# A change to a kernel

A Trainium2 kernel in Tile for eight cores. Each change is traced through the code before it is run; then its result is given, and at the end why.

## The inputs

From the reference program:

~~~python
D_MODEL = 2048
BATCH = 1
SEQ = 256
DEPTH = 1
CHUNK = 64
H_A = 8
DK_A = 128
DV_A = 128
D_A = H_A * DK_A
H_B = 8
DH_B = 128
D_B = H_B * DH_B
N_PAST_CHUNKS = 8
BAND = N_PAST_CHUNKS + 1
REL_FUTURE = CHUNK - 1
REL_PAST = 2 * CHUNK - 1
N_REL = REL_FUTURE + REL_PAST + 1
D_FF = -(-8 * D_MODEL // (3 * 256)) * 256
N_IN = 4 * D_A + 3 * D_B + 2 * D_MODEL
EPS = 1e-6
N_MIXERS = 3
EXPAND = 2
D_INNER = EXPAND * D_MODEL
CHUNK_2 = 128
A_GROUPS = 8
A_GROUP_DIM = D_INNER // A_GROUPS
B_GROUPS = 8
B_GROUP_DIM = D_INNER // B_GROUPS
POOL_WINDOWS = (2, 4, 8, 16)
C_GROUPS = len(POOL_WINDOWS)
C_GROUP_DIM = D_INNER // C_GROUPS
_drawn_inputs = setup_float32
def setup_float32(seed=0):
    out = dict(first_inputs(seed))
    for name, value in second_inputs(seed + 1).items():
        if name != "x":
            out[name + "_2"] = value
    return out
def setup_float32(seed=0):
    import zlib
    import numpy as np
    out = dict(_drawn_inputs(seed))
    spreads = {}
    factors = {'b_gate': 8.0,
     'norm_mix': 5.113,
     'norm_ffn': 15.246,
     'hgrn_lb_logits': 2.679,
     'hgrn_out_gain': 7.382,
     'q_gain': 8.0,
     'k_gain': 8.0,
     'rel_bias': 22.373,
     'a_v_gain_2': 59.624,
     'a_norm_2': 8.0,
     'a_b_s_2': 8.0}
    for name, (base, spread) in spreads.items():
        noise = np.random.default_rng([zlib.crc32(name.encode()), seed]).standard_normal(out[name].shape)
        drawn = base * np.exp(spread * noise) if base else spread * noise
        out[name] = __import__('jax').numpy.asarray(drawn.astype(out[name].dtype))
    for name, factor in factors.items():
        out[name] = (out[name] * factor).astype(out[name].dtype)
    return out
def setup_inputs():
    return {k: jnp.asarray(v).astype(jnp.bfloat16) for k, v in setup_float32(0).items()}
~~~

## The kernel

This version passes the check below. Parts that the changes do not touch are left out, as marked.

~~~python
from contextlib import ExitStack
import numpy as np
import concourse.bass as bass
from concourse import mybir
BF = mybir.dt.bfloat16
F32 = mybir.dt.float32
AF = mybir.ActivationFunctionType
OP = mybir.AluOpType
AX = mybir.AxisListType
ALL = ("core_a", "core_b", "hbm")
EPS = 1e-6
D = 2048
NL = 8
def input_shard_spec():
    return {
        "b_gate": (None, None),
        "norm_ffn": (None, ALL),
        "hgrn_lb_logits": (None, ALL),
        "hgrn_out_gain": (None, ALL),
        "rel_bias": (None, ALL, None),
        "w_proj_a": (None, None, ALL),
        "w_proj_b": (None, None, ALL),
        "w_out": (None, None, ALL),
        "w_ffn_out": (None, ALL, None),
        "a_norm_2": (None, ALL),
        "a_v_gain_2": (None, ALL),
# ... lines 27 to 31 left out
def kernel(tc, ins, outs):
    nc = tc.nc
    groups = [list(range(8))]
    V, S, T, G = nc.vector, nc.scalar, nc.tensor, nc.gpsimd
    pid = nc.sync.partition_id()
    ET = mybir.EngineType
    with ExitStack() as es0:
        def pool(name, bufs=1, kind="sb", **kw):
            f = {"sb": tc.sbuf_pool, "ps": tc.psum_pool}[kind]
            return es0.enter_context(f(name=name, bufs=bufs, **kw))
        cp = pool("const")
        wp = pool("wring", 20)
        b4p = pool("b4", 3)
        dstp = pool("dst")
        ap = pool("act")
        mp = pool("tmp", 2)
        dp = es0.enter_context(tc.tile_pool(name="dram", bufs=1, space=bass.MemoryType.DRAM))
# ... lines 49 to 52 left out
        es0.enter_context(tc.manual_schedule(engines={ET.PE, ET.SP, ET.Activation, ET.DVE, ET.Pool}))
        def shaped(v, shape):
            if len(shape) == 2:
                return v.rearrange("p (a b) -> p a b", a=shape[0])
            if len(shape) == 3:
                return v.rearrange("p (a b c) -> p a b c", a=shape[0], b=shape[1])
            return v
        def b4(name, shape=(8, 256)):
            t = b4p.tile([128, 2064], BF, name=name, tag="b4")
            return shaped(t[:, 0:int(np.prod(shape))], shape)
        def accA():
            return accpA.tile([128, 512], F32, name="accA", tag="accA")
        def accB():
            return accpB.tile([128, 512], F32, name="accB", tag="accB")
        turn = [0]
        def acc():
            turn[0] += 1
            return accA() if turn[0] % 2 else accB()
        def acc2():
            return accp2.tile([128, 512], F32, name="acc2", tag="acc2")
        def tpf():
            return tpp.tile([128, 512], F32, name="tpf", tag="tp")
        def tpb():
            return tpp.tile([128, 1024], BF, name="tpb", tag="tp")
        dst = [dstp.tile([128, 2064], BF, name=f"dst{i}") for i in range(6)]
        vall = [dstp.tile([128, 8, 2], BF, name=f"vall{h}") for h in range(2)]
        def dview(i, shape):
            return shaped(dst[i][:, 0:int(np.prod(shape))], shape)
        cc = es0.enter_context(tc.collective(replica_groups=groups, shared_outs=[d[:] for d in dst + vall], sems=16))
        cursor = [0]
        def exchange(dst_, src, a2a=False):
            sem = cc.sems[cursor[0]]
            cursor[0] += 1
            if a2a:
                n = cc.remote_dma_broadcast_einops(dst_, src, remote_sem=sem, rearrange="R p S f -> S p R f")
            else:
                n = cc.remote_dma_broadcast_einops(dst_, src, remote_sem=sem, repeat="R p f -> S p R f")
            cc.wait_inc(sem, n, acquire=[dst_])
        pending, issued = [], []
        DEPTH = 3
        def gate(ins_):
            pending.append(ins_)
        def dep(d, on):
            tc.add_manual_dep(d.ins, on.ins.name,
                              mybir.DependencyInfo(mybir.DependencyClass.Sync, mybir.DependencyReason.DATA),
                              reason="order")
        def wdma(limit=True, **kw):
            d = nc.sync.dma_start(**kw)
            while pending:
                dep(d, pending.pop())
            return d
        def wtile(shape):
            t = wp.tile([128, 2048], BF, name="w", tag="w")
            return shaped(t[:, 0:int(np.prod(shape))], shape)
        def slot(ds):
            issued.append(ds)
        gm16 = cp.tile([16, 128], BF, name="gm16")
        S.dma_start(out=gm16[:], in_=ins["norm_mix"][0, :].rearrange("(j p) -> j p", p=128))
        x_sb = []
        for h in range(2):
            t = b4(f"x{h}", (D,))
            n = 4 if h == 0 else 2
            for i in range(n):
                sl = slice(i * D // n, (i + 1) * D // n)
                wdma(out=t[:, sl], in_=ins["x"][0, h * 128:(h + 1) * 128, sl])
            x_sb.append(t)
        w_in = ins["w_in"][0, :, :].rearrange("(j p) (s c) -> p j s c", p=128, c=1024)
        wA, wB, wG = [], [], []
        w_g = ins["w_in"][0, :, 7168:11264].rearrange("(j p) (s c) -> p j s c", p=128, c=2048)
        def load_wG(q):
            t = wtile((4, 2, 256))
            for sgm in range(2):
                d = wdma(out=t[:, :, sgm, :], in_=w_g[:, q * 4:q * 4 + 4, sgm, bass.ds(pid * 256, 256)])
            slot(d)
            wG.append(t)
        for q in range(4):
            t = wtile((4, 3, 128))
            for sgm in range(3):
                wdma(out=t[:, :, sgm, :], in_=w_in[:, q * 4:q * 4 + 4, sgm, bass.ds(pid * 128, 128)])
            wA.append(t)
            if q % 2 == 1:
                load_wG(q // 2)
        I32 = mybir.dt.int32
        cst = cp.tile([128, 19 * 128], BF, name="cst")
        ident = cst[:, 0:128]
        anti = cst[:, 128:256]
        suf = cst[:, 256:384]
# ... lines 140 to 143 left out
        identf = cp.tile([128, 128], F32, name="identf")
        ident2 = cp.tile([128, 128], BF, name="ident2")
        tI = mp.tile([128, 128], I32, name="tI", bufs=1)
        pI = mp.tile([128, 128], I32, name="pI", bufs=1)
        dF = mp.tile([128, 128], F32, name="dF", bufs=1)
        sF = mp.tile([128, 128], F32, name="sF", bufs=1)
        xF = mp.tile([128, 128], F32, name="xF", bufs=1)
        wz = cp.tile([128, 512], BF, name="wz")
# ... lines 152 to 157 left out
        def bc_load(ap_, n, name):
            t = cp.tile([128, n], BF, name=name)
            G.dma_start(out=t[:], in_=ap_.partition_broadcast(128))
            return t
        def col_load(ap_, k, name):
            t = cp.tile([128, k], BF, name=name)
            with nc.allow_non_contiguous_dma("small"):
                G.dma_start(out=t[:], in_=ap_.rearrange("(j p) -> p j", p=128))
            f = cp.tile([128, k], F32, name=name + "f")
            return f, t
        lgt = bc_load(ins["hgrn_lb_logits"][:, :].rearrange("a b -> (a b)"), 256, "lgt")
        ext = dp.tile([1, 512], BF, name="ext")
# ... lines 170 to 176 left out
        G.iota(dF[:], pattern=[[1, 128]], base=0, channel_multiplier=-1, allow_small_or_imprecise_dtypes=True)
        G.iota(sF[:], pattern=[[1, 128]], base=-127, channel_multiplier=1, allow_small_or_imprecise_dtypes=True)
        tb = mp.tile([128, 8, 128], BF, name="tb", tag="t2d")[:, 0:7, :]
        G.memset(tb, 0.0)
# ... lines 181 to 183 left out
        nhalf = cp.tile([128, 2], F32, name="nhalf")
        G.memset(nhalf[:], -0.5)
        epst = cp.tile([128, 1], F32, name="epst")
        G.memset(epst[:], EPS)
        onesf = cp.tile([128, 128], F32, name="onesf")
        G.memset(onesf[:], 1.0)
        one1 = cp.tile([128, 1], F32, name="one1")
        G.memset(one1[:], 1.0)
        onesb = cp.tile([128, 1], BF, name="onesb")
        G.memset(onesb[:], 1.0)
        gout = bc_load(ins["hgrn_out_gain"][0, :], 128, "gout")
        qg, qgb = col_load(ins["q_gain"][0, :], 1, "qg")
        kg, kgb = col_load(ins["k_gain"][0, :], 1, "kg")
        brev = cp.tile([128, 256], BF, name="brev")
        e_ap = ext[0:1, 0:256]
        G.dma_start(out=brev[:], in_=bass.AP(tensor=e_ap.tensor, offset=e_ap.offset, ap=[[1, 128], [1, 256]]))
        for q in range(4):
            t = wtile((4, 3, 128))
            for sgm in range(3):
                wdma(out=t[:, :, sgm, :], in_=w_in[:, q * 4:q * 4 + 4, 4 + sgm, bass.ds(pid * 128, 128)])
            wB.append(t)
        wS = wtile((16, 128))
        for q in range(2):
            wdma(out=wS[:, q * 8:q * 8 + 8, :], in_=w_in[:, q * 8:q * 8 + 8, 3, bass.ds(pid * 128, 128)])
        bgt = cp.tile([128, 4], BF, name="bgt")
        with nc.allow_non_contiguous_dma("small"):
            for sgm in range(2):
                wdma(out=bgt[:, 2 * sgm:2 * sgm + 2],
                     in_=ins["b_gate"][0, bass.ds(pid * 256 + sgm * 2048, 256)].rearrange("(j p) -> p j", p=128))
        for q in range(2, 4):
            load_wG(q)
        def limited(d):
            if len(issued) >= DEPTH:
                dep(d, issued[-DEPTH])
        xm = ap.tile([128, 2, 256], BF, name="xm")
        wdma(out=xm[:], in_=ins["x"][0, :, bass.ds(pid * 256, 256)].rearrange("(h p) c -> p h c", p=128))
        wP = []
        for nm in ("w_proj_a", "w_proj_b"):
            t = wtile((8, 256))
            d = wdma(out=t, in_=ins[nm][0, :, :].rearrange("(j p) c -> p j c", p=128))
            limited(d)
            slot(d)
            wP.append(t)
        vgain = cp.tile([128, 512], BF, name="vgain")
        fnorm = cp.tile([128, 256], BF, name="fnorm")
        ws = cp.tile([128, 128], BF, name="ws")
        ganb = cp.tile([128, 2], BF, name="ganb")
        gan = cp.tile([128, 2], F32, name="gan")
        bsb = cp.tile([128, 1], BF, name="bsb")
        bs = cp.tile([128, 1], F32, name="bs")
        def load_late():
            with nc.allow_non_contiguous_dma("small"):
                wdma(out=ganb[:], in_=ins["a_norm_2"][0, :].rearrange("(j p) -> p j", p=128))
                wdma(out=bsb[:], in_=ins["a_b_s_2"][0, 0, :].rearrange("(j p) -> p j", p=128))
            wdma(out=ws[:], in_=ins["a_w_s_2"][0, 0, :, :])
            wdma(out=vgain[:], in_=ins["a_v_gain_2"][0, :].partition_broadcast(128))
            wdma(out=fnorm[:], in_=ins["final_norm_2"][:].partition_broadcast(128))
        wO, wf, wFO, wAI, wAO = [], [], {}, {}, []
        def load_wO(qs_):
            for q in qs_:
                t = wtile((8, 256))
                d = wdma(out=t, in_=ins["w_out"][0, q * 1024:(q + 1) * 1024, :].rearrange("(j p) c -> p j c", p=128))
                limited(d)
                slot(d)
                wO.append(t)
        w_f = ins["w_ffn_in"][0, :, :].rearrange("(j p) (g c) -> p j g c", p=128, g=2)
        FK = (128, 128, 128, 128, 128, 64)
        def load_wf(pc, qs_, gs_=(0, 1)):
            if len(wf) <= pc:
                wf.append([])
            n, nj = (256, 4) if pc == 0 else (448, 2)
            for q in qs_:
                if gs_[0] == 0:
                    wf[pc].append(wtile((nj, 2, n)))
                t = wf[pc][q]
                for g in gs_:
                    d = wdma(out=t[:, :, g, :], in_=w_f[:, q * nj:q * nj + nj, g, bass.ds(pid * 704 + pc * 256, n)])
                    if g == 0:
                        limited(d)
                if gs_[-1] == 1:
                    slot(d)
        def load_FO(ks_):
            for k in ks_:
                t = wtile((2048,))
                d = wdma(out=t[0:FK[k], :], in_=ins["w_ffn_out"][0, k * 128:k * 128 + FK[k], :])
                limited(d)
                slot(d)
                wFO[k] = t
        w_a = ins["a_w_in_2"][0, :, :].rearrange("(j p) (s c) -> p j s c", p=128, c=4096)
        def load_AI(sgm, qs_=range(4)):
            wAI.setdefault(sgm, [])
            for q in qs_:
                t = wtile((4, 512))
                d = wdma(out=t, in_=w_a[:, q * 4:q * 4 + 4, sgm, bass.ds(pid * 512, 512)])
                limited(d)
                slot(d)
                wAI[sgm].append(t)
        def load_AO():
            for k in range(4):
                t = wtile((2048,))
                d = wdma(out=t, in_=ins["a_w_out_2"][0, k * 128:(k + 1) * 128, :])
                limited(d)
                slot(d)
                wAO.append(t)
        def rsqrt(out, mean):
            G.tensor_scalar(out, mean, EPS, None, op0=OP.add)
            G.tensor_tensor(out, out, nhalf[:, 0:out.shape[1]], op=OP.pow)
        def rsqrt_act(out, mean):
            S.activation(out, mean, AF.Ln, bias=epst[:])
            S.activation(out, out, AF.Exp, scale=-0.5)
        def hilo(out, src):
            V.tensor_copy(out[:, 0:1], src)
            V.tensor_tensor(out[:, 1:2], src, out[:, 0:1], op=OP.subtract)
        wps = accB()
        def warm0(n):
            for _ in range(n):
                T.matmul(wps[:], lhsT=wz[:, 0:128], rhs=wz[:], start=True, stop=True)
        S.preload_act_table_set("natural_log_exp_and_others")
        hT = ap.tile([128, 16, 256], BF, name="hT")
        gmixf = cp.tile([128, 16], F32, name="gmixf")
        warm0(5)
        ps = tpb()
        T.transpose(ps[:, 0:16], gm16[:], ident[0:16, 0:16])
        V.tensor_copy(gmixf[:], ps[:, 0:16])
        rx, hrx, rxs, nrx = [], [], [], []
        for h in range(2):
            for j4 in range(4):
                ps = tpb()
                for jj in range(4):
                    j = j4 * 4 + jj
                    T.transpose(ps[:, jj * 128:(jj + 1) * 128], x_sb[h][:, j * 128:(j + 1) * 128], ident)
                warm0(1)
                V.tensor_tensor(hT[:, j4 * 4:j4 * 4 + 4, h * 128:(h + 1) * 128],
# ... lines 317 to 319 left out
            ss = mp.tile([128, 1], F32, name="ssx")
            S.activation(junk, x_sb[h], AF.Square, scale=D ** -0.5, accum_out=ss[:])
            r = cp.tile([128, 1], F32, name=f"rx{h}")
            rsqrt_act(r[:], ss[:])
            rx.append(r)
        lb = cp.tile([128, 128], F32, name="lb")
        omlh = cp.tile([128, 128], F32, name="omlh")
        mx = mp.tile([128, 128], F32, name="lbm", bufs=1)
        e01 = mp.tile([128, 2, 128], F32, name="e01", bufs=1)
        V.tensor_tensor(mx[:], lgt[:, 0:128], lgt[:, 128:256], op=OP.max)
        for i in range(2):
            V.tensor_tensor(e01[:, i, :], lgt[:, i * 128:(i + 1) * 128], mx[:], op=OP.subtract)
        S.activation(e01[:], e01[:], AF.Exp)
        S.preload_act_table_set("silu_and_others")
        V.tensor_tensor(mx[:], e01[:, 0, :], e01[:, 1, :], op=OP.add)
        V.reciprocal(mx[:], mx[:])
        V.tensor_tensor(lb[:], e01[:, 0, :], mx[:], op=OP.mult)
# ... lines 337 to 339 left out
        for h in range(2):
            a = cp.tile([128, 1], F32, name=f"hrx{h}")
            b = cp.tile([128, 1], F32, name=f"rxs{h}")
            V.tensor_scalar(a[:], rx[h][:], 0.5, None, op0=OP.mult)
            V.tensor_scalar(b[:], rx[h][:], 128.0 ** -0.5, None, op0=OP.mult)
            nrx.append(cp.tile([128, 1], F32, name=f"nrx{h}"))
# ... lines 346 to 355 left out
        V.tensor_copy(mask3[:, 0, :], tb[:, 0, :])
        V.tensor_tensor(mask3[:, 1:7, :], tb[:, 1:7, :], tb[:, 0:6, :], op=OP.subtract)
        V.tensor_copy(mask3[:, 7, :], ident)
        V.tensor_scalar(anti, sF[:], 0.0, None, op0=OP.is_equal)
        V.tensor_scalar(identf[:], xF[:], 0.0, None, op0=OP.is_equal)
# ... lines 361 to 363 left out
        qkg = cp.tile([128, 1], F32, name="qkg")
# ... lines 365 to 367 left out
        dg = mp.tile([128, 2, 128], F32, name="dg", bufs=1)
        for h in range(2):
            G.tensor_scalar(dg[:, h, :], identf[:], rx[h][:], None, op0=OP.mult)
        def proj_q(pss, w, n, q):
            for h in range(2):
                for jj in range(4):
                    j = q * 4 + jj
                    T.matmul(pss[h][:, 0:n], lhsT=hT[:, j, h * 128:(h + 1) * 128], rhs=w[q][:, jj, :, :],
                             start=(j == 0), stop=(j == 15))
        gps = [acc2(), acc2()]
        def gates(q, jr=range(4)):
            for jj in jr:
                j = q * 4 + jj
                for i in range(4):
                    T.matmul(gps[i // 2][:, (i % 2) * 256:(i % 2) * 256 + 256],
                             lhsT=wG[q][:, jj, i // 2, (i % 2) * 128:(i % 2) * 128 + 128],
                             rhs=hT[:, j, :], start=(j == 0 and i % 2 == 0), stop=(j == 15), skip_group_check=True)
# ... lines 385 to 390 left out
        th = mp.tile([128, 2, 128], F32, name="th0", tag="u1")
        f = mp.tile([128, 2, 128], F32, name="f", tag="u1")
        lf = mp.tile([128, 2, 128], F32, name="lf", tag="u2")
        lh = mp.tile([128, 2, 2, 128], BF, name="lh", tag="u3")
        kk = mp.tile([128, 2, 128], BF, name="kk", bufs=1)
        qs = mp.tile([128, 2, 128], BF, name="qs", bufs=1)
        gs = mp.tile([128, 2, 128], F32, name="gs", tag="u2")
        vv = mp.tile([128, 2, 128], BF, name="vv", bufs=1)
# ... lines 399 to 414 left out
        kqT = mp.tile([128, 2, 2, 128], BF, name="kqT", tag="u3")
        ps = tpb()
# ... lines 417 to 420 left out
        E = [mp.tile([128, NL, 128], BF, name="E", tag="t2a") for _ in range(2)]
        qt = [mp.tile([128, NL, 128], BF, name="qt", tag="t2b") for _ in range(2)]
        kt = [mp.tile([128, NL, 128], BF, name="kt", tag="t2c") for _ in range(2)]
        sc = [mp.tile([128, NL * 128], BF, name="sc", tag="t2d") for _ in range(2)]
        def decay(h, b2):
            sl = slice(b2 * 512, (b2 + 1) * 512)
            dps = accA()
            T.matmul(dps[:], lhsT=lh[:, 0, h, :], rhs=lev[:, sl], start=True, stop=False)
            T.matmul(dps[:], lhsT=lh[:, 1, h, :], rhs=lev[:, sl], start=False, stop=True)
            S.activation(E[h][:, b2 * 4:b2 * 4 + 4, :], dps[:].rearrange("p (a b) -> p a b", a=4), AF.Exp)
            lo, hi = b2 * 4, b2 * 4 + 4
            kh = min(hi, 7)
            V.tensor_tensor(kt[h][:, lo:kh, :], E[h][:, lo:kh, :],
                            kqT[:, h, 0:1, :].to_broadcast([128, kh - lo, 128]), op=OP.mult)
            V.tensor_tensor(qt[h][:, lo:hi, :], E[h][:, lo:hi, :],
                            kqT[:, h, 1:2, :].to_broadcast([128, hi - lo, 128]), op=OP.mult)
        def scores(h, b2):
            sl = slice(b2 * 512, (b2 + 1) * 512)
            sps = accA()
            for l in range(b2 * 4, b2 * 4 + 4):
                o = sps[:, (l - b2 * 4) * 128:(l - b2 * 4 + 1) * 128]
                if l < 7:
                    T.matmul(o, lhsT=kt[h][:, l, :], rhs=qt[h][:, l, :], start=True, stop=True)
                else:
                    T.matmul(o, lhsT=kqT[:, h, 0, :], rhs=kqT[:, h, 1, :], start=True, stop=True)
            V.tensor_tensor(sc[h][:, sl], sps[:], mask[:, sl], op=OP.mult)
        st = cp.tile([128, 128], BF, name="state")
        ya = mp.tile([128, 2, 128], BF, name="ya", bufs=1)
        ops = []
        def hgrn_o(h):
            if h == 0:
                ob = accA()
                ops.extend([ob[:, 0:128], ob[:, 128:256]])
            o = ops[h]
            if h == 1:
                T.matmul(o, lhsT=qt[1][:, 7, :], rhs=st[:], start=True, stop=False)
            for l in range(8):
                T.matmul(o, lhsT=sc[h][:, l * 128:(l + 1) * 128], rhs=vv[:, h, :], start=(h == 0 and l == 0), stop=(l == 7))
        sso = mp.tile([128, 2], F32, name="sso", bufs=1)
        def hgrn_sq(h):
            jk = mp.tile([128, 128], BF, name="jk")
            S.activation(jk[:], ops[h], AF.Square, scale=128.0 ** -0.5, accum_out=sso[:, h:h + 1])
# ... lines 463 to 465 left out
        ps = tpf()
        rbc = cp.tile([128, 256], F32, name="rbc")
# ... lines 468 to 472 left out
        sp = tpf()
        T.matmul(sp[:, 0:128], lhsT=suf, rhs=lh[:, 0, 0, :], start=True, stop=False)
        T.matmul(sp[:, 0:128], lhsT=suf, rhs=lh[:, 1, 0, :], start=False, stop=True)
        esf = mp.tile([128, 128], BF, name="es", bufs=1)
        S.activation(esf[:], sp[:, 0:128], AF.Exp)
        ks = mp.tile([128, 128], BF, name="ks", bufs=1)
# ... lines 479 to 486 left out
        ssq = mp.tile([128, 2, 2], F32, name="ssqk", bufs=1)
        qk = [mp.tile([128, 2, 128], F32, name="qk", tag="u4") for _ in range(2)]
        vb = [cp.tile([128, 128], BF, name=f"vb{h}") for h in range(2)]
        for h in range(2):
            for i in range(2):
                jk = mp.tile([128, 128], BF, name="jk")
# ... lines 493 to 512 left out
        kTs = cp.tile([128, 256], F32, name="kTs")
        qT = [mp.tile([128, 128], F32, name="qT") for _ in range(2)]
        sg = mp.tile([128, 2, 128], F32, name="sg", tag="u1")
# ... lines 516 to 518 left out
        bg2 = cp.tile([128, 4], F32, name="bg2")
# ... lines 520 to 531 left out
        P = [mp.tile([128, 256], BF, name="P") for _ in range(2)]
        sm = [mp.tile([128, 1], F32, name="sm") for _ in range(2)]
        for h in range(2):
# ... lines 535 to 540 left out
            nm = mp.tile([128, 1], F32, name="nm")
# ... lines 542 to 551 left out
        PT = mp.tile([128, 3, 128], BF, name="PT", bufs=1)
        ps = tpb()
# ... lines 554 to 559 left out
        def y_send(y, name, di):
            msg = ap.tile([128, 2, 128], BF, name=name)
            ps = tpb()
            for h in range(2):
                T.transpose(ps[:, h * 128:(h + 1) * 128], y[:, h, :], ident)
            e = V.tensor_copy(msg[:], ps[:, 0:256].rearrange("p (a b) -> p a b", a=2))
            d = dview(di, (8, 2, 128))
            exchange(d.rearrange("p r a b -> p r (a b)"), msg[:].rearrange("p a b -> p (a b)"))
            return d, e
        gates(2, jr=range(3, 4))
        yb = mp.tile([128, 2, 128], BF, name="yb", bufs=1)
        yaall, _ = y_send(ya, "yamsg", 0)
        op_ = tpf()
        T.matmul(op_[:, 0:128], lhsT=PT[:, 0, :], rhs=vb[0][:], start=True, stop=True)
        T.matmul(op_[:, 128:256], lhsT=PT[:, 1, :], rhs=vb[0][:], start=True, stop=False)
        T.matmul(op_[:, 128:256], lhsT=PT[:, 2, :], rhs=vb[1][:], start=False, stop=True)
        for h in range(2):
            V.tensor_scalar(yb[:, h, :], op_[:, h * 128:(h + 1) * 128], sm[h][:], None, op0=OP.mult)
# ... lines 578 to 584 left out
        gT = ap.tile([128, 4, 256], F32, name="gT")
        S.preload_act_table_set("silu_and_others")
        for i in range(4):
            V.tensor_tensor(gT[:, i, :], gps[i // 2][:, (i % 2) * 256:(i % 2) * 256 + 256], rbc[:], op=OP.mult)
            S.activation(gT[:, i, :], gT[:, i, :], AF.Tanh, bias=bg2[:, i:i + 1], scale=0.5)
        mall, xall, x2all = [None] * 2, [None] * 2, [None] * 2
        mmsg = [ap.tile([128, 2, 128], BF, name=f"mmsg{h}") for h in range(2)]
        x1 = [ap.tile([128, 2, 128], F32, name=f"x1T{h}") for h in range(2)]
        xmsg = [ap.tile([128, 258], BF, name=f"xmsg{h}") for h in range(2)]
        ymsg2 = [ap.tile([128, 258], BF, name=f"ymsgb{h}") for h in range(2)]
        x2 = [ap.tile([128, 2, 128], F32, name=f"x2T{h}") for h in range(2)]
        mA = [mp.tile([128, 2, 128], F32, name="mrg", tag="u4") for _ in range(2)]
        mps = [None, None]
        def mergeA(h, blks=(0, 1)):
            hs = slice(h * 128, (h + 1) * 128)
            if blks[0] == 0:
                mps[h] = acc()
            ps = mps[h]
            for blk in blks:
                for r in range(8):
                    T.matmul(ps[:, blk * 128:(blk + 1) * 128], lhsT=wP[0][:, r, blk * 128:(blk + 1) * 128],
                             rhs=yaall[:, r, h, :], start=(r == 0), stop=(r == 7))
            if blks[-1] == 1:
                V.scalar_tensor_tensor(mA[h][:], gT[:, 0:2, hs], 1.0, ps[:, 0:256].rearrange("p (a b) -> p a b", a=2),
                                       op0=OP.add, op1=OP.mult)
        def mergeB(h):
            hs = slice(h * 128, (h + 1) * 128)
            for blk in range(2):
                ps = acc()
# ... lines 614 to 616 left out
                m = mp.tile([128, 128], F32, name="mb")
                V.scalar_tensor_tensor(m[:], gT[:, 2 + blk, hs], 1.0, ps[:, 0:128], op0=OP.add, op1=OP.mult)
                e = V.tensor_tensor(mmsg[h][:, blk, :], m[:], mA[h][:, blk, :], op=OP.add)
            mall[h] = dview(2 + h, (8, 2, 128))
            exchange(mall[h].rearrange("p r a b -> p r (a b)"), mmsg[h][:].rearrange("p a b -> p (a b)"))
            return e
        def warm(n):
            ps = acc()
            for _ in range(n):
                T.matmul(ps[:], lhsT=ident, rhs=lev[:, 0:512], start=True, stop=True)
        mergeA(0)
        mergeA(1, (0,))
# ... lines 629 to 634 left out
        def send_x(h, msg, src, gain, sq, dst_, di):
            if src is not None:
                V.tensor_tensor(msg[h][:, 0:256].rearrange("p (a b) -> p a b", a=2), src,
                                gain[:].unsqueeze(2).to_broadcast([128, 2, 128]), op=OP.mult)
            sp = tpf()
            for blk in range(2):
                T.matmul(sp[:, 0:1], lhsT=sq[:, blk, :], rhs=onesb[:], start=(blk == 0), stop=(blk == 1))
            V.tensor_copy(msg[h][:, 256:257], sp[:, 0:1])
            e = V.tensor_tensor(msg[h][:, 257:258], sp[:, 0:1], msg[h][:, 256:257], op=OP.subtract)
            dst_[h] = dview(di, (8, 258))
            exchange(dst_[h], msg[h][:])
            return e
        hgain = cp.tile([128, 2], F32, name="hgain")
        V.tensor_scalar(hgain[:], gffn[:], 0.5, None, op0=OP.mult)
        def outp(h, mid=None):
            pss = [acc(), acc()]
            sq = mp.tile([128, 2, 128], BF, name="sq")
            for blk in range(2):
                o = pss[blk][:, 0:128]
                T.matmul(o, lhsT=xm[:, h, blk * 128:(blk + 1) * 128], rhs=ident2[:], start=True, stop=False)
                for j in range(16):
                    T.matmul(o, lhsT=wO[j // 8][:, j % 8, blk * 128:(blk + 1) * 128],
                             rhs=mall[h][:, j // 2, j % 2, :], start=False, stop=(j == 15))
                    if mid and blk == 0 and j == 4:
                        mid()
                S.activation(sq[:, blk, :], o, AF.Square, scale=0.5 * D ** -0.5)
                V.tensor_scalar(xmsg[h][:, blk * 128:(blk + 1) * 128], o, hgain[:, blk:blk + 1], None, op0=OP.mult)
            return sq, pss
        def outp_fin(h, pss):
            for blk in range(2):
                V.tensor_scalar(x1[h][:, blk, :], pss[blk][:, 0:128], 0.5, None, op0=OP.mult)
        warm(2)
        sq0, ps0 = outp(0)
        def mid_x():
            gate(send_x(0, xmsg, None, gffn, sq0, xall, 4))
            load_wf(0, (3,))
            outp_fin(0, ps0)
# ... lines 672 to 677 left out
        load_wf(1, range(8))
        load_FO((5, 0, 1, 2, 3, 4))
        load_late()
        load_AI(1)
        def rstd_all(src, name, act=False):
            s_ = mp.tile([128, 1], F32, name=name + "s")
            V.tensor_reduce(s_[:], src[:, :, 256:258], axis=AX.XY, op=OP.add)
            r = mp.tile([128, 1], F32, name=name)
            (rsqrt_act if act else rsqrt)(r[:], s_[:])
            return r
        part, rcv, sqs = [None] * 2, [None] * 2, [None] * 2
        actT = [ap.tile([128, 6, 128], BF, name=f"actT{h}") for h in range(2)]
        rff = [None, None]
        def xT(src, h, j):
            return src[h][:, j // 2, (j % 2) * 128:(j % 2) * 128 + 128]
        def ffn_a(h):
            rff[h] = rstd_all(xall[h], "r1")
            ps = acc()
            for j in range(16):
                T.matmul(ps[:], lhsT=xT(xall, h, j), rhs=wf[0][j // 4][:, j % 4, :, :], start=(j == 0), stop=(j == 15))
            return ffn_act(h, ps[:, 0:256], ps[:, 256:512], 256)
        def ffn_b(h, p2, js):
            for j in js:
                for g in range(2):
                    T.matmul(p2[g][:, 0:448], lhsT=xT(xall, h, j), rhs=wf[1][j // 2][:, j % 2, g, :],
                             start=(j == 0), stop=(j == 15))
        def ffn_act(h, pg, pu, n):
            sl = mp.tile([128, 448], F32, name="sil", tag="t2a")
            S.activation(sl[:, 0:n], pg, AF.Silu, scale=rff[h][:])
            act = mp.tile([128, 448], BF, name="actf")
            V.scalar_tensor_tensor(act[:, 0:n], pu, rff[h][:], sl[:, 0:n], op0=OP.mult, op1=OP.mult)
            return act
        def ffn_t(h, pc, act):
            n = 256 if pc == 0 else 448
            ps = tpb()
            for i in range(0, n, 128):
                c = min(128, n - i)
                T.transpose(ps[0:c, i:i + 128], act[:, i:i + c], ident)
            if pc == 0:
                V.tensor_copy(actT[h][:, 0:2, :], ps[:, 0:256].rearrange("p (a b) -> p a b", a=2))
            else:
                V.tensor_copy(actT[h][:, 2:5, :], ps[:, 0:384].rearrange("p (a b) -> p a b", a=3))
                V.tensor_copy(actT[h][0:64, 5, :], ps[0:64, 384:512])
        def evac(dst_, g, ps):
            o = dst_[:, 2 * g:2 * g + 2, :].rearrange("p a b -> p (a b)")
            if g == 3:
                S.activation(o[:, 0:224], ps[:, 0:224], AF.Copy)
                return V.tensor_copy(o[:, 224:512], ps[:, 224:512])
            if g % 2 == 0:
                S.activation(o, ps[:], AF.Copy)
                return None
            return V.tensor_copy(o, ps[:])
        def ffn_out(h, act2, mid=None, mid2=None):
            part[h] = b4(f"part{h}")
            rcv[h] = dview(h, (8, 256))
            pss = [acc() for _ in range(4)]
            def mm(g, ks_):
                for k in ks_:
                    T.matmul(pss[g][:], lhsT=actT[h][0:FK[k], k, :], rhs=wFO[k][0:FK[k], g * 512:(g + 1) * 512],
                             start=(k == 0), stop=(k == 4))
            for g in range(4):
                mm(g, (0, 1))
            if act2 is not None:
                ffn_t(h, 1, act2)
            if mid:
                mid()
            for g in range(4):
                mm(g, (5,))
            for g in (0, 1, 2):
                mm(g, (2, 3, 4))
                evac(part[h], g, pss[g])
                if mid2 and g == 0:
                    mid2()
            mm(3, (2, 3, 4))
            e = evac(part[h], 3, pss[3])
            exchange(rcv[h], part[h], a2a=True)
            return e
        def x2_sum(h):
            ps = tpf()
            for blk in range(2):
                for r in range(8):
                    T.matmul(ps[:, blk * 128:(blk + 1) * 128], lhsT=rcv[h][:, r, blk * 128:(blk + 1) * 128], rhs=ident,
                             start=(r == 0), stop=(r == 7))
            V.tensor_tensor(x2[h][:], ps[:, 0:256].rearrange("p (a b) -> p a b", a=2), x1[h][:], op=OP.add)
            sq = mp.tile([128, 2, 128], BF, name="sq")
            S.activation(sq[:], x2[h][:], AF.Square, scale=D ** -0.5)
            sqs[h] = sq
        part2, rcv2 = [None] * 2, [None] * 2
        vmsg = [ap.tile([128, 2], BF, name=f"vmsg{h}") for h in range(2)]
        ygT = [ap.tile([128, 4, 128], BF, name=f"ygT{h}") for h in range(2)]
        ra, hra, vps, us, vst = [None] * 2, [None] * 2, [None] * 2, [None] * 2, [None] * 2
        def a_rstd(h):
            ra[h] = rstd_all(x2all[h], "r2")
            hra[h] = mp.tile([128, 1], F32, name="hr2")
            V.tensor_scalar(hra[h][:], ra[h][:], 0.5, None, op0=OP.mult)
        def aproj(ps, h, sgm, qs_):
            for q in qs_:
                for jj in range(4):
                    j = q * 4 + jj
                    T.matmul(ps[:], lhsT=x2all[h][:, j // 2, (j % 2) * 128:(j % 2) * 128 + 128],
                             rhs=wAI[sgm][q][:, jj, :], start=(j == 0), stop=(j == 15))
        def v_fin(h, pv):
            v_ = mp.tile([128, 512], F32, name="gv", tag="t2a")
            S.activation(v_[:], pv[:], AF.Gelu_apprx_tanh, scale=ra[h][:])
            jk = mp.tile([128, 512], BF, name="jkv", bufs=1)
            vss = mp.tile([128, 1], F32, name="vss")
            S.activation(jk[:], v_[:], AF.Square, scale=4096.0 ** -0.5, accum_out=vss[:])
            hilo(vmsg[h][:], vss[:])
            exchange(vall[h][:], vmsg[h][:])
            vp = mp.tile([128, 512], BF, name="vp", tag="u2")
            V.tensor_tensor(vp[:], v_[:], vgain[:], op=OP.mult)
            vps[h] = vp
        def u_fin(h, pu):
            u = mp.tile([128, 512], F32, name="u", tag="t2b")
            S.activation(u[:], pu[:], AF.Gelu_apprx_tanh, scale=ra[h][:])
            us[h] = u
        def g_fin(h, pg):
            t_ = mp.tile([128, 512], F32, name="th", tag="t2c")
            S.activation(t_[:], pg[:], AF.Tanh, scale=hra[h][:])
            V.scalar_tensor_tensor(t_[:], t_[:], 1.0, pg[:], op0=OP.add, op1=OP.mult)
            V.scalar_tensor_tensor(us[h][:], t_[:], hra[h][:], us[h][:], op0=OP.mult, op1=OP.mult)
        def v_rstd(h):
            vs = mp.tile([128, 1], F32, name="vs")
            V.tensor_reduce(vs[:], vall[h][:], axis=AX.XY, op=OP.add)
            rsqrt(vs[:], vs[:])
            wss = mp.tile([128, 128], BF, name="wss")
            V.tensor_scalar(wss[:], wsT[:], vs[:], None, op0=OP.mult)
            vst[h] = wss
        def mix(h):
            psv = acc2()
            T.matmul(psv[:], lhsT=vst[h][:], rhs=vps[h][:], start=True, stop=True)
            return psv
        def y_fin(h, psv):
            y = mp.tile([128, 512], BF, name="yg", tag="u3")
            V.scalar_tensor_tensor(y[:], psv[:], bs[:], us[h][:], op0=OP.add, op1=OP.mult)
            return y
        def a_t(h, y):
            ps = tpb()
            for i in range(4):
                T.transpose(ps[:, i * 128:(i + 1) * 128], y[:, i * 128:(i + 1) * 128], ident)
            V.tensor_copy(ygT[h][:], ps[:, 0:512].rearrange("p (a b) -> p a b", a=4))
        def a_out(h, mid=None):
            part2[h] = b4(f"part2{h}")
            rcv2[h] = dview(2 + h, (8, 256))
            for g in range(4):
                ps = acc()
                for k in range(4):
                    T.matmul(ps[:], lhsT=ygT[h][:, k, :], rhs=wAO[k][:, g * 512:(g + 1) * 512], start=(k == 0), stop=(k == 3))
                if mid and g == 2:
                    mid()
                evac(part2[h], g, ps)
            exchange(rcv2[h], part2[h], a2a=True)
        fmsg = [ap.tile([128, 258], BF, name=f"fmsg{h}") for h in range(2)]
        fall, fps = [None, None], [None, None]
        def fin_pre(h, bank):
            fps[h] = [bank(), bank()]
            for blk in range(2):
                T.matmul(fps[h][blk][:, 0:128], lhsT=x2[h][:, blk, :], rhs=identf[:], start=True, stop=False)
        def fin_sum(h):
            fss = mp.tile([128, 2], F32, name="fss")
            for blk in range(2):
                o = fps[h][blk][:, 0:128]
                for r in range(8):
                    T.matmul(o, lhsT=ident, rhs=rcv2[h][:, r, blk * 128:(blk + 1) * 128], start=False, stop=(r == 7))
                jk = mp.tile([128, 128], BF, name="jkf")
                S.activation(jk[:], o, AF.Square, scale=D ** -0.5, accum_out=fss[:, blk:blk + 1])
                if blk == 0:
                    V.tensor_tensor(fmsg[h][:, 0:128], o, fnorm[:, 0:128], op=OP.mult)
            V.tensor_tensor(fmsg[h][:, 128:256], fps[h][1][:, 0:128], fnorm[:, 128:256], op=OP.mult)
            V.tensor_tensor(fmsg[h][:, 256:257], fss[:, 0:1], fss[:, 1:2], op=OP.add)
            V.scalar_tensor_tensor(fmsg[h][:, 257:258], fss[:, 0:1], fss[:, 1:2], fmsg[h][:, 256:257],
                                   op0=OP.add, op1=OP.subtract)
            fall[h] = dview(h, (8, 258))
            exchange(fall[h], fmsg[h][:])
        def fin_out(h):
            r = rstd_all(fall[h], "rf", act=True)
            o = b4(f"o{h}")
            for lo, hi, act in ((6, 8, True), (0, 2, False), (2, 4, False), (4, 6, False)):
                oc = o[:, lo:hi, :]
                if act:
                    S.activation(oc, fall[h][:, lo:hi, 0:256], AF.Copy, scale=r[:])
                else:
                    V.tensor_scalar(oc, fall[h][:, lo:hi, 0:256], r[:], None, op0=OP.mult)
                q = nc.scalar if act else nc.sync
                q.dma_start(out=outs[0][0, h * 128:(h + 1) * 128, lo * 256:hi * 256], in_=oc.rearrange("p a b -> p (a b)"))
        a0 = ffn_a(0)
        b0 = ffn_a(1)
# ... lines 865 to 876 left out
        def mid():
            V.tensor_copy(gan[:], ganb[:])
            V.tensor_copy(bs[:], bsb[:])
            x2_sum(0)
        def mid2():
            gated.append(send_x(0, ymsg2, x2[0][:], gan, sqs[0], x2all, 4))
# ... lines 883 to 890 left out
        wsT = cp.tile([128, 128], F32, name="wsT")
        ps = tpb()
        T.transpose(ps[:, 0:128], ws[:], ident)
        V.tensor_copy(wsT[:], ps[:, 0:128])
        a_rstd(0)
# ... lines 896 to 898 left out
        aproj(pv, 0, 1, range(3, 4))
        pu = acc2()
        aproj(pu, 0, 0, range(1))
        e = send_x(1, ymsg2, x2[1][:], gan, sqs[1], x2all, 5)
        gate(e)
        load_AI(2, range(1, 4))
        load_AO()
        v_fin(0, pv)
        aproj(pu, 0, 0, range(1, 4))
        u_fin(0, pu)
        v_rstd(0)
        a_rstd(1)
# ... lines 911 to 913 left out
        v_fin(1, pv)
        pu = acc()
        aproj(pu, 1, 0, range(4))
        u_fin(1, pu)
        v_rstd(1)
        pg = acc()
# ... lines 920 to 939 left out
~~~

## The check

Each version is built for the chip and then run in the instruction-level simulator with its race detector on. The run must end, and the outputs must be finite and agree with the reference within bounds. A version can fail by a data race, a semaphore race, a deadlock, NaN or inf, wrong values, a read of memory that it has not written, or a refusal by the build. The simulator fills memory that was never written with NaN and refuses most reads of bytes that still belong to an earlier tile. Tile gives a tile its slot at its first write; tiles of one tag take their slots in the order in which the code first writes them, while other ready work may be reordered; a deadlock over slots is found when the kernel is built.

## Change 1, to the kernel above

~~~diff
--- before.py
+++ after.py
@@ -74,7 +74,7 @@
             return tpp.tile([128, 512], F32, name="tpf", tag="tp")
         def tpb():
             return tpp.tile([128, 1024], BF, name="tpb", tag="tp")
-        dst = [dstp.tile([128, 2064], BF, name=f"dst{i}") for i in range(6)]
+        dst = [dstp.tile([128, 2080], BF, name=f"dst{i}") for i in range(6)]
         vall = [dstp.tile([128, 8, 2], BF, name=f"vall{h}") for h in range(2)]
         def dview(i, shape):
             return shaped(dst[i][:, 0:int(np.prod(shape))], shape)
@@ -291,9 +291,6 @@
         def rsqrt_act(out, mean):
             S.activation(out, mean, AF.Ln, bias=epst[:])
             S.activation(out, out, AF.Exp, scale=-0.5)
-        def hilo(out, src):
-            V.tensor_copy(out[:, 0:1], src)
-            V.tensor_tensor(out[:, 1:2], src, out[:, 0:1], op=OP.subtract)
         wps = accB()
         def warm0(n):
             for _ in range(n):
@@ -639,8 +636,7 @@
             sp = tpf()
             for blk in range(2):
                 T.matmul(sp[:, 0:1], lhsT=sq[:, blk, :], rhs=onesb[:], start=(blk == 0), stop=(blk == 1))
-            V.tensor_copy(msg[h][:, 256:257], sp[:, 0:1])
-            e = V.tensor_tensor(msg[h][:, 257:258], sp[:, 0:1], msg[h][:, 256:257], op=OP.subtract)
+            e = V.tensor_copy(msg[h][:, 256:258].bitcast(F32), sp[:, 0:1])
             dst_[h] = dview(di, (8, 258))
             exchange(dst_[h], msg[h][:])
             return e
@@ -681,7 +677,7 @@
         load_AI(1)
         def rstd_all(src, name, act=False):
             s_ = mp.tile([128, 1], F32, name=name + "s")
-            V.tensor_reduce(s_[:], src[:, :, 256:258], axis=AX.XY, op=OP.add)
+            V.tensor_reduce(s_[:], src[:, :, 256:src.shape[2]].bitcast(F32), axis=AX.XY, op=OP.add)
             r = mp.tile([128, 1], F32, name=name)
             (rsqrt_act if act else rsqrt)(r[:], s_[:])
             return r
@@ -780,9 +776,7 @@
             v_ = mp.tile([128, 512], F32, name="gv", tag="t2a")
             S.activation(v_[:], pv[:], AF.Gelu_apprx_tanh, scale=ra[h][:])
             jk = mp.tile([128, 512], BF, name="jkv", bufs=1)
-            vss = mp.tile([128, 1], F32, name="vss")
-            S.activation(jk[:], v_[:], AF.Square, scale=4096.0 ** -0.5, accum_out=vss[:])
-            hilo(vmsg[h][:], vss[:])
+            S.activation(jk[:], v_[:], AF.Square, scale=4096.0 ** -0.5, accum_out=vmsg[h][:].bitcast(F32))
             exchange(vall[h][:], vmsg[h][:])
             vp = mp.tile([128, 512], BF, name="vp", tag="u2")
             V.tensor_tensor(vp[:], v_[:], vgain[:], op=OP.mult)
@@ -798,7 +792,7 @@
             V.scalar_tensor_tensor(us[h][:], t_[:], hra[h][:], us[h][:], op0=OP.mult, op1=OP.mult)
         def v_rstd(h):
             vs = mp.tile([128, 1], F32, name="vs")
-            V.tensor_reduce(vs[:], vall[h][:], axis=AX.XY, op=OP.add)
+            V.tensor_reduce(vs[:], vall[h][:].bitcast(F32), axis=AX.XY, op=OP.add)
             rsqrt(vs[:], vs[:])
             wss = mp.tile([128, 128], BF, name="wss")
             V.tensor_scalar(wss[:], wsT[:], vs[:], None, op0=OP.mult)
@@ -827,14 +821,14 @@
                     mid()
                 evac(part2[h], g, ps)
             exchange(rcv2[h], part2[h], a2a=True)
-        fmsg = [ap.tile([128, 258], BF, name=f"fmsg{h}") for h in range(2)]
+        fmsg = [ap.tile([128, 260], BF, name=f"fmsg{h}") for h in range(2)]
         fall, fps = [None, None], [None, None]
         def fin_pre(h, bank):
             fps[h] = [bank(), bank()]
             for blk in range(2):
                 T.matmul(fps[h][blk][:, 0:128], lhsT=x2[h][:, blk, :], rhs=identf[:], start=True, stop=False)
         def fin_sum(h):
-            fss = mp.tile([128, 2], F32, name="fss")
+            fss = fmsg[h][:, 256:260].bitcast(F32)
             for blk in range(2):
                 o = fps[h][blk][:, 0:128]
                 for r in range(8):
@@ -844,15 +838,12 @@
                 if blk == 0:
                     V.tensor_tensor(fmsg[h][:, 0:128], o, fnorm[:, 0:128], op=OP.mult)
             V.tensor_tensor(fmsg[h][:, 128:256], fps[h][1][:, 0:128], fnorm[:, 128:256], op=OP.mult)
-            V.tensor_tensor(fmsg[h][:, 256:257], fss[:, 0:1], fss[:, 1:2], op=OP.add)
-            V.scalar_tensor_tensor(fmsg[h][:, 257:258], fss[:, 0:1], fss[:, 1:2], fmsg[h][:, 256:257],
-                                   op0=OP.add, op1=OP.subtract)
-            fall[h] = dview(h, (8, 258))
+            fall[h] = dview(h, (8, 260))
             exchange(fall[h], fmsg[h][:])
         def fin_out(h):
             r = rstd_all(fall[h], "rf", act=True)
             o = b4(f"o{h}")
-            for lo, hi, act in ((6, 8, True), (0, 2, False), (2, 4, False), (4, 6, False)):
+            for lo, hi, act in ((6, 8, True), (0, 3, False), (3, 6, False)):
                 oc = o[:, lo:hi, :]
                 if act:
                     S.activation(oc, fall[h][:, lo:hi, 0:256], AF.Copy, scale=r[:])
~~~

### Trace

1. Hunks in order.
 - `dst` tiles: six, width 2064 to 2080 bf16.
 - `hilo` is deleted.
 - `send_x`: one copy into `msg[h][:, 256:258].bitcast(F32)` replaces the hi/lo pair. It reads the `tp` PSUM tile, and `e` is now that copy.
 - `rstd_all`: reduces `src[:, :, 256:src.shape[2]].bitcast(F32)`.
 - `v_fin`: `accum_out` goes straight into `vmsg[h]` as F32; tag `vss` disappears.
 - `v_rstd`: reduces `vall[h]` as F32.
 - `fmsg`: width 258 to 260. `fss` becomes a view of its last four bf16 columns and tag `fss` disappears. Two V ops go, and `fall` becomes (8, 260).
 - `fin_out`: two V chunks of three blocks replace three of two.

2. Do the new extents fit? `fall` needs 8*260 = 2080 elements, and `dst` is now exactly 2080. The slot of r = 7 covers 1820 to 2079, so it ends at the tile edge. Other views take 8*258 = 2064 or 2048 from the front and `dview` cuts by `np.prod(shape)`, so their layout is unchanged. `b4` keeps 2064 and serves `o` with 2048. SBUF growth is 32 bytes times six, less the removed small tags. That is too small to matter, and the total cannot be formed.

3. Alignment of the F32 views. The Trainium skill's SBUF page requires a start at a multiple of the element size. `msg[h]` column 256 is byte 512. In `xall`, slot r starts at 516r bytes and its statistic at 516r + 512: 512 for r = 0, 2576 for r = 4, 4124 for r = 7, all multiples of 4. In `fall` it is 520r + 512: 512, 2592, 4152, also multiples of 4. `vall` has slots at 4r. Element steps halve evenly: partition 2080 to 1040, slot 258 to 129 or 260 to 130, and tile rows 258, 260 and 2 are even. The last dimension has unit step and an even count, so every cast has whole elements.

4. Shapes of the reductions. For `xall` and `x2all`, `src.shape[2]` is 258, so the slice 256:258 becomes [128, 8, 1] F32 and XY sums eight values. For `fall` it is 260, so the slice becomes [128, 8, 2] and sums sixteen values: eight cores times two block sums. Before, the hi and lo parts summed to the same quantity. `vall[h]` [128, 8, 2] becomes [128, 8, 1], eight values. Does any sender still write the hi/lo form into a destination read as F32? The `send_x` calls feed `xall` and `x2all` and all go through the changed body; `v_fin` feeds `vall`; `fin_sum` feeds `fall`. Every printed sender and reader pair changed together.

5. Does deleting `hilo` leave a caller? The only printed call was in `v_fin`, and it is gone. Parts are left out, so nothing further is assumed.

6. Who writes each statistic before it is sent? In `send_x`, `V.tensor_copy` F32 PSUM to F32 SBUF writes bytes 512 to 515; the first 256 columns come from `outp` or the tensor op above. In `v_fin`, the accumulator output writes all 4 bytes of `vmsg[h]` before `exchange(vall[h][:], vmsg[h][:])`. In `fin_sum`, blk 0 writes `fss[:, 0:1]`, which is bytes 512 to 515, and blk 1 writes 516 to 519. The 520-byte row is complete: columns 0:128 in the loop, 128:256 after it, 256:260 by the accumulators.

7. Does removing V ops lose an order? Previously the exchange of `fmsg` waited on V, which had waited on ScalarE's `fss`. Now ScalarE writes the message tile itself. The view comes from `fmsg[h]`, so its accesses are recorded against that tile, and the exchange that reads the tile depends on both writers. The same holds for `vmsg`. ScalarE's accumulators and V's multiplies touch disjoint bytes in `fmsg`. Their shared PSUM bank `o` (ScalarE read, V read) is as before, and Tile serialises two engines on one bank. In `send_x`, `e` is the last V write of the message, so `gate(e)` still hangs on the end of it.

8. Engine legality. ScalarE may write an F32 accumulator output to SBUF. V copies one PSUM input to SBUF, and the reduction has one SBUF input with F32 output. `fss` is an access pattern, and `fss[:, blk:blk + 1]` slices it to [128, 1].

9. Transport. `exchange` moves `msg[h][:]` as bf16 into a bf16 view, with the same dtype on both sides, so no cast touches the bits. Might the low half of an F32 look like a bf16 NaN? For some values bits 14 to 7 are all ones, so as bf16 it reads as NaN or inf. No arithmetic reads those columns as bf16: `xT` stops at column 255, `x2all` operands stop at (j % 2)*128 + 128 ≤ 256, and `fin_out` takes 0:256. Only the copy passes over them, and a copy preserves bytes. Whether the simulator objects to such patterns in a copy is not shown by any line; this remains a residual risk.

10. Reuse of `dst` 0 and 1 by `fall` across cores. The slot pitch grows from 258 to 260, and `rcv` used 256, so a remote write of slot r lands at different columns than `rcv` used. The old reader of those bytes is `x2_sum(h)`. A sender reaches `exchange(fall[h], ...)` only after its `rcv2[h]` arrived from all cores, and each core sends `part2[h]` from `a_out(h)`. That needs `x2all[h]`, hence `x2_sum(h)`'s result. The old reads are thus finished on every core whatever the pitch. The exchange count is unchanged, so `cc.sems` indices keep their places.

11. `fin_out` coverage: 6:8 goes to columns 1536:2048, 0:3 to 0:768, 3:6 to 768:1536. Every column is written once. The V operands are [128, 3, 256], inside `o` and inside the 260 pitch. Each output DMA reads only its own chunk.

12. Precision. The sent statistic is full F32 instead of hi plus lo in bf16, so accuracy does not drop. `rsqrt` takes the F32 sum as before.

13. Weighing: no printed line yields a fault. The riskiest new access is the F32 view `src[:, :, 256:src.shape[2]].bitcast(F32)` over received bf16 bytes. It is closed by the even strides of step 3 and by the matching F32 writes in `send_x` and `fin_sum`. The remaining doubt is the NaN-looking halves in the copy of step 9. The forecast is a pass.

Verdict before the run: it passes the check (chance of passing: 83 in 100).

### Result

The version produced NaN or inf.

~~~text
concourse.bass_interp.WorkerFailure: Worker process crashed during simulation: 2 (exit code 1), 3 (exit code 1), 5 (exit code 1), 6 (exit code 1), 7 (exit code 1)
Worker 2 raised bass_rust.NonfiniteError: xmsg0_818 has 1 nan elements, 0.0030281007751937986%
(The other workers' errors are in this exception's `raised`, and on stderr.)
~~~

## Trying a fix

Step 9 left this open. `xmsg0` holds 128 * 258 = 33024 bf16 elements; one is 0.0030281%: a statistic's low half, read as bf16 by `send_x`'s exchange. The exchange must carry the bytes as F32, in `send_x`, `v_fin` and `fin_sum` alike; all sixteen semaphores are likely used, barring separate messages.

~~~diff
--- before.py
+++ after.py
@@ -639,5 +639,5 @@
             e = V.tensor_copy(msg[h][:, 256:258].bitcast(F32), sp[:, 0:1])
             dst_[h] = dview(di, (8, 258))
-            exchange(dst_[h], msg[h][:])
+            exchange(dst_[h].bitcast(F32), msg[h][:].bitcast(F32))
             return e
         hgain = cp.tile([128, 2], F32, name="hgain")
@@ -778,5 +778,5 @@
             jk = mp.tile([128, 512], BF, name="jkv", bufs=1)
             S.activation(jk[:], v_[:], AF.Square, scale=4096.0 ** -0.5, accum_out=vmsg[h][:].bitcast(F32))
-            exchange(vall[h][:], vmsg[h][:])
+            exchange(vall[h][:].bitcast(F32), vmsg[h][:].bitcast(F32))
             vp = mp.tile([128, 512], BF, name="vp", tag="u2")
             V.tensor_tensor(vp[:], v_[:], vgain[:], op=OP.mult)
@@ -840,5 +840,5 @@
             V.tensor_tensor(fmsg[h][:, 128:256], fps[h][1][:, 0:128], fnorm[:, 128:256], op=OP.mult)
             fall[h] = dview(h, (8, 260))
-            exchange(fall[h], fmsg[h][:])
+            exchange(fall[h].bitcast(F32), fmsg[h][:].bitcast(F32))
         def fin_out(h):
             r = rstd_all(fall[h], "rf", act=True)
~~~

Each F32 word is a true statistic or two bf16 payload values whose finite upper half keeps the word finite. Receivers still read the payload as bf16, so a bad value there stays visible. Row bytes 516, 4 and 520 divide by four, and counts and exchange order stay. The new risk is the remote broadcast refusing a cast view of a shared destination, notably `vall` with a last dimension of one. A pass is likely. Chance of passing: 84 in 100.

The patched version passed the check.

The run confirms that the bf16 view in the sends raised the stop. The bytes sent are unchanged, so the patch only quiets the check and gives up no part of the change; it was not run on a chip. The casts in `v_fin` and `fin_sum` are not proven separately. "must carry the bytes as F32" is too strong: hi and lo as finite bf16 passed before, though a return to them would take back the change. The semaphore count rests partly on left-out lines.

## Why change 1 failed

The deciding rule comes from the message and the passing run: a non-finite element in the source of such a send, judged in the dtype of the operand read, stops the run. Before the change the hi and lo columns were finite bf16 numbers.

On a chip only the checker objects: the Trainium skill's DMA page gives plain copy as memcpy, a cast needs differing dtypes or a float32r destination, and no printed arithmetic reads those columns as bf16.

The trace in hindsight. Step 9 reached the place and asked the right question, then leaned on "Only the copy passes over them, and a copy preserves bytes". That answers what the bytes become. It leaves open what a checker that fails on NaN sees when a bf16 operand is read. The step kept this as "a residual risk", gave no frequency, and step 13 still forecast a pass. Step 13 also named the wrong access as the riskiest: the received F32 view is sound, and the patched version keeps it.

Printed code was enough to size it. Column 256 of `msg[h][:]`, the low half of the fp32, which comes first in memory, is raw mantissa. There are 128 partitions per message, two `xmsg` messages per core and eight cores. If the bits are roughly random, about 1 in 256 reads as NaN, which gives roughly eight hits in `xmsg` alone, so some hit was nearly certain.

Step 12 looked only at accuracy. It missed the other property of the removed pair: `V.tensor_copy(msg[h][:, 256:257], sp[:, 0:1])` and the subtraction left two finite bf16 numbers. The offsets in steps 2 and 3 recount correctly. Step 2 does not mention the two `fmsg` tiles, whose rows widen by 4 bytes per partition each; that has no part in the failure.

To carry over. When a change packs fp32 bits into a bf16 tile, check the dtype of every operand that moves them, copies and sends included, and count how many low halves could read as NaN or inf.
